# A change to a kernel

A Trainium2 kernel in raw Bass. Each change is traced through the code before it is run; then its result is given, and at the end why.

## The inputs

From the reference program:

~~~python
D_MODEL = 2048
BATCH = 1
SEQ = 256
DEPTH = 2
ROPE_THETA = 10000.0
RMS_EPS = 1e-6
DIFF_SUBLN_EPS = 1e-5
A_HEAD_DIM = 128
A_HEADS = D_MODEL // 256
A_WIDTH = A_HEADS * A_HEAD_DIM
MOBA_BLOCK = 256
MOBA_TOPK = 3
MOBA_Q_CHUNK = 64
B_HEAD_DIM = 128
B_HEADS = D_MODEL // 512
B_WIDTH = 2 * B_HEADS * B_HEAD_DIM
DENSE_Q_BLOCK = 128
EVEN_IN = 3 * A_WIDTH + 3 * B_WIDTH
EVEN_OUT = A_WIDTH + B_WIDTH
C_HEAD_DIM = 64
C_Q_HEADS = D_MODEL // C_HEAD_DIM
C_KV_HEADS = C_Q_HEADS // 8
C_WINDOW = 128
C_Q_WIDTH = C_Q_HEADS * C_HEAD_DIM
C_KV_WIDTH = C_KV_HEADS * C_HEAD_DIM
ODD_IN = C_Q_WIDTH + 2 * C_KV_WIDTH
FFN_HIDDEN = -(-8 * D_MODEL // (3 * 256)) * 256
N_EVEN = (DEPTH + 1) // 2
N_ODD = DEPTH // 2
N_MOD = 6
kernel_name = "hybrid_moba_diff_swa_adaln_trunk"
_drawn_inputs = setup_inputs
def setup_inputs(seed: int = 0) -> dict:
    key = jax.random.key(seed)
    ks = jax.random.split(key, 17)
    def nrm(k, shape, s):
        return jax.random.normal(k, shape, jnp.float32) * s
    return {
        "x": nrm(ks[0], (BATCH, SEQ, D_MODEL), 1.0),
        "c": nrm(ks[1], (BATCH, D_MODEL), 1.0),
        "ada_w": nrm(ks[2], (DEPTH, D_MODEL, N_MOD * D_MODEL), 0.5 * D_MODEL ** -0.5),
        "ada_b": nrm(ks[3], (DEPTH, N_MOD * D_MODEL), 0.02),
        "ab_w_in": nrm(ks[4], (N_EVEN, D_MODEL, EVEN_IN), D_MODEL ** -0.5),
        "ab_w_out": nrm(ks[5], (N_EVEN, EVEN_OUT, D_MODEL), EVEN_OUT ** -0.5),
        "diff_lambda": nrm(ks[6], (N_EVEN, 4, B_HEAD_DIM), 0.1),
        "diff_subln": 1.0 + nrm(ks[7], (N_EVEN, 2 * B_HEAD_DIM), 0.02),
        "swa_w_in": nrm(ks[8], (N_ODD, D_MODEL, ODD_IN), D_MODEL ** -0.5),
        "swa_b_in": nrm(ks[9], (N_ODD, ODD_IN), 0.02),
        "swa_w_out": nrm(ks[10], (N_ODD, C_Q_WIDTH, D_MODEL), C_Q_WIDTH ** -0.5),
        "swa_b_out": nrm(ks[11], (N_ODD, D_MODEL), 0.02),
        "swa_sinks": nrm(ks[12], (N_ODD, C_Q_HEADS), 0.5),
        "ffn_w_in": nrm(ks[13], (DEPTH, D_MODEL, 2 * FFN_HIDDEN), D_MODEL ** -0.5),
        "ffn_w_out": nrm(ks[14], (DEPTH, FFN_HIDDEN, D_MODEL), FFN_HIDDEN ** -0.5),
        "final_norm": 1.0 + nrm(ks[15], (D_MODEL,), 0.02),
    }
def setup_inputs(seed=0):
    import zlib
    import numpy as np
    out = dict(_drawn_inputs(seed))
    spreads = {}
    factors = {'diff_subln': 8.0,
     'swa_b_in': 8.0,
     'swa_b_out': 8.0,
     'swa_sinks': 8.0,
     'final_norm': 2.741}
    for name, (base, spread) in spreads.items():
        noise = np.random.default_rng([zlib.crc32(name.encode()), seed]).standard_normal(out[name].shape)
        drawn = base * np.exp(spread * noise) if base else spread * noise
        out[name] = jnp.asarray(drawn.astype(out[name].dtype))
    for name, factor in factors.items():
        out[name] = (out[name] * factor).astype(out[name].dtype)
    return out
~~~

## The kernel

This version passes the check below. Parts that the changes do not touch are left out, as marked.

~~~python
from contextlib import ExitStack
import numpy as np
import concourse.bass as bass
from concourse import mybir
ALU = mybir.AluOpType
ACT = mybir.ActivationFunctionType
F32 = mybir.dt.float32
F32R = mybir.dt.float32r
BF16 = mybir.dt.bfloat16
AX_X = mybir.AxisListType.X
ds = bass.ds
P = 128
D = 2048
SEQ = 256
TT = SEQ // P
NT = 512
KT = D // P
# ... lines 18 to 23 left out
ADA_RAW = 2
# ... lines 25 to 30 left out
MASKED = -1e30
# ... lines 32 to 37 left out
    def __init__(self, prev, n, blocks, pairs, ada, src=None, src0=0, evacs=None, lag=0, tiles_at=None):
# ... lines 39 to 41 left out
        self.src, self.src0 = src, src0
# ... lines 43 to 61 left out
        last = max(u for u in range(self.quads) if u % RAW == t % RAW)
# ... lines 63 to 86 left out
AB_PE = {0: "scores", 4: "pT01", 6: "pT23", 8: "out", 11: "yT"}
AB_ACT = {4: "exps", 8: "copy0", 10: "copy2", 12: "norm", 15: "hi"}
AB_DVE = {4: "tops", 5: "recip", 8: "copy1", 10: "copy3", 12: "y", 15: "lo"}
# ... lines 90 to 98 stand in the diff
AB_K_AT = (4, 22, 20, 20)
AB0_SLOT = (1, 2, 0)
C_LAST = 8 * 5 + 12
# ... lines 102 to 110 left out
def c_base(w):
    return 8 * (w // 2) + 12 + 4 * (w % 2)
def heads_before(u, kind):
    return {"A": 4 * u, "B": 2 * u + 4, "C": 4 * u - 4}[kind]
def kernel_program(nc, T):
# ... lines 116 to 142 left out
    with ExitStack() as ctx:
        def sb(name, shape, dt=F32):
            return ctx.enter_context(nc.sbuf_tensor(name, shape, dt))
        def sem(name):
            return ctx.enter_context(nc.semaphore(name))
# ... lines 148 to 150 left out
        hT_hi = sb("hT_hi", [P, KT, SEQ], F32R)
        hT_lo = sb("hT_lo", [P, KT, SEQ], F32R)
# ... lines 153 to 155 left out
        ada_raw = sb("ada_raw", [P, ADA_RAW, 4, NT])
        spare = sb("spare", [P, 2048])
        cond = sb("cond", [P, D])
        work = sb("work", [P, 4096])
        gate = sb("gate", [P, D])
# ... lines 161 to 168 stand in the diff
        sinks = sb("sinks", [P, 32])
        ada_bias = sb("ada_bias", [P, 2, 6, KT])
        mod = sb("mod", [P, 2, 6, KT])
        ssq = sb("ssq", [P, 8])
# ... lines 173 to 175 left out
        top = sb("top", [P, TT, 4])
        negtop = sb("negtop", [P, TT, 4])
        den = sb("den", [P, TT, 4])
        rden = sb("rden", [P, 2, TT, 4])
# ... lines 180 to 182 left out
        ps = ctx.enter_context(nc.psum_tensor("ps", [P, 8 * 512], F32))
        def bank(b, n=1):
            return ps[:, b * 512:(b + n) * 512]
        nat = work[:, 0:1024].rearrange("p (t n) -> p t n", t=TT)
        nat_k = work[:, 2048:3072].rearrange("p (t n) -> p t n", t=TT)
        qT = work[:, 1024:2048].rearrange("p (h s) -> p h s", h=4)
        y = work[:, 1024:2048].rearrange("p (t n) -> p t n", t=TT)
# ... lines 190 to 202 stand in the diff
        upd = work[:, 2048:3072].rearrange("p (t n) -> p t n", t=TT)
        bias_o = ada_raw[:, 0, 3, :]
        half_c = [ada_raw[:, 0, 1:3, :]] + [work[:, a:a + 1024].rearrange("p (t n) -> p t n", t=TT) for a in (2048, 3072, 0)]
        xg = ada_raw[:, :, :, :].rearrange("p s a n -> p s (a n)")
# ... lines 207 to 210 left out
        masks, lam_prod, lam_rows = work[:, 1024:1280], work[:, 1280:1536], work[:, 1536:2048]
# ... lines 212 to 266 left out
        qT_copied = sem("qT_copied")
        kT_done = sem("kT_done")
        kT_copied = sem("kT_copied")
# ... lines 270 to 275 stand in the diff
        pT_dve = sem("pT_copied_dve")
        o_done = sem("o_done")
        sub_sq = sem("subln_square_done")
# ... lines 279 to 281 left out
        yT_done = sem("yT_done")
        yTh_done = sem("yT_hi_done")
        yTl_done = sem("yT_lo_done")
# ... lines 285 to 296 left out
        def _(sp):
# ... lines 298 to 307 left out
            def weights(ph, i, t):
                sp.wait_ge(lo_ready, LO_CREDIT + 2 * (ph.quad(i, t) - ph.raw_distance(t) + 1))
                sp.dma_start(raw[:, t % RAW, :, :].rearrange("p a n -> p (a n)"),
                             T[ph.src][ph.src0 + i * ph.quads + t]).then_inc(raw_landed[t % RAW], 16)
# ... lines 312 to 335 left out
            for t in range(TT):
                for h, done in ((1, out_dve), (0, out_act)):
                    sp.wait_ge(done, t + 1)
                    half = slice(h * (D // 2), (h + 1) * (D // 2))
# ... lines 340 to 371 left out
        def _(act):
            def hi(ph, i, p):
# ... lines 374 to 386 left out
            def final_half(t):
                act.wait_ge(inverse_final, t + 1)
                nc.scalar.activation(xn[:, t, 0:D // 2], xg[:, t, 0:D // 2], ACT.Copy,
                                     scale=rstd[:, t:t + 1]).then_inc(out_act, 1)
# ... lines 391 to 406 left out
            def normalise_last(n):
                act.wait_ge(rstd_last, n)
                for c in range(2, 4):
                    nc.scalar.activation(xn[:, 1, c * NT:(c + 1) * NT], x[:, 1, c * NT:(c + 1) * NT], ACT.Copy,
                                         scale=rstd[:, 1:2]).then_inc(xn_act, 1)
            def norm_out(n, nxt):
                shift, scale = mod[:, n // 2, 3 * (n % 2), :], mod[:, n // 2, 3 * (n % 2) + 1, :]
                def modulate(c):
                    act.wait_ge(xT_done, 4 * (n - 1) + c + 1)
                    for k in range(2):
                        kt = 4 * c + k
                        o = ps[:, kt * SEQ:(kt + 1) * SEQ]
                        last = nc.scalar.activation(o, o, ACT.Identity, bias=shift[:, kt:kt + 1],
                                                    scale=scale[:, kt:kt + 1])
                    last.then_inc(mod_act, 1)
                def halve(b, banks):
# ... lines 423 to 426 left out
                    nc.scalar.activation(xT_hi[:, 2 * b:2 * (b + banks), :],
                                         bank(b, banks).rearrange("p (k s) -> p k s", s=SEQ), ACT.Copy).then_inc(xh_done, 1)
# ... lines 429 to 441 left out
            def gate_row(n):
                act.wait_ge(gate_spread, n + 1)
                nc.scalar.activation(gate[:, D // 2:D], bank(6, 2), ACT.Copy).then_inc(gate_copied_act, 1)
            def copy_qT(u):
                act.wait_ge(qT_done, u + 1)
                nc.scalar.activation(qT, bank(4, 2).rearrange("p (h s) -> p h s", h=4), ACT.Copy).then_inc(qT_copied, 1)
            def copy_kT(u):
                act.wait_ge(kT_done, u + 1)
                nc.scalar.activation(kT, bank(6, 2).rearrange("p (h s) -> p h s", h=4), ACT.Copy).then_inc(kT_copied, 1)
            def copy_v(u):
                act.wait_ge(pair_used, UNIT[u][0].used(UNIT[u][1], 2) if u else USED_CREDIT + AB0.pair(0, 22))
                nc.scalar.activation(v_ab, bank(2 * (u % 2) if u else 2, 2).rearrange("p (t n) -> p t n", t=TT),
                                     ACT.Copy).then_inc(v_copied, 1)
            def exps(u, scale, pr, c=False):
                act.wait_ge(top_done, u + 1)
                if c:
# ... lines 458 to 472 stand in the diff
                for t in range(TT):
                    for h in range(2):
                        last = nc.scalar.activation(y[:, t, 256 * h:256 * h + 256],
                                                    ps[:, (4 + t) * 512 + 256 * h:(4 + t) * 512 + 256 * h + 256],
# ... lines 477 to 480 left out
            def y_hi(u, at, n, b):
                act.wait_ge(yT_done, u + 1)
                nc.scalar.activation(hT_hi[:, ds(at, n), :], ps[:, b * 512:b * 512 + n * SEQ].rearrange("p (k s) -> p k s", k=n),
                                     ACT.Copy).then_inc(yTh_done, 1)
# ... lines 485 to 487 left out
            nc.scalar.activation(cond[:, 0:D // 2], bank(0, 2), ACT.Copy).then_inc(cond_half, 1)
# ... lines 489 to 496 left out
            def normalise(c):
                for t in range(TT):
                    last = nc.scalar.activation(xn[:, t, c * NT:(c + 1) * NT], x[:, t, c * NT:(c + 1) * NT], ACT.Copy,
                                                scale=rstd[:, t:t + 1])
                last.then_inc(xn_done, 1)
            normalise(0)
            for j in range(8):
# ... lines 504 to 507 left out
                for k in range(2):
                    kt = 2 * j + k
                    o = ps[:, (6 + j % 2) * 512 + k * SEQ:(6 + j % 2) * 512 + (k + 1) * SEQ]
                    last = nc.scalar.activation(o, o, ACT.Identity, bias=mod[:, 0, 0, kt:kt + 1],
                                                scale=mod[:, 0, 1, kt:kt + 1])
                last.then_inc(x0m_done, 1)
                act.wait_ge(x0m_done, j + 1)
                nc.scalar.activation(xT_hi[:, 2 * j:2 * j + 2, :], bank(6 + j % 2).rearrange("p (k s) -> p k s", k=2),
                                     ACT.Copy).then_inc(x0h_done, 1)
# ... lines 517 to 573 left out
            def ffn(layer):
# ... lines 575 to 582 left out
                def hidden_hi(h0, j, b):
                    act.wait_ge(hidT_done, HT_CREDIT + h0 + j + 1)
                    nc.scalar.activation(hT_hi[:, ds(2 * j, 2), :], bank(4 + b).rearrange("p (k s) -> p k s", k=2),
                                         ACT.Copy).then_inc(hTh_done, 1)
# ... lines 587 to 618 left out
            to_norm(2, FFN[0][2][1], C_KV)
            for p in range(AHEAD, 8):
                hi(C_KV, 0, p)
            def c_stages(g):
                for w in range(C_UNITS):
                    u, stage = 4 + w, C_ACT.get(g - c_base(w))
                    pr = probs_c[w % 2]
# ... lines 626 to 641 stand in the diff
                            act.wait_ge(qT_done, 5 + 2 * c + half)
                            nc.scalar.activation(qT[:, 2 * half:2 * half + 2, :],
                                                 bank(2).rearrange("p (h s) -> p h s", h=2), ACT.Copy).then_inc(qT_copied, 1)
# ... lines 645 to 661 left out
        def _(dve):
            tt = nc.vector.tensor_tensor
            stt = nc.vector.scalar_tensor_tensor
            def lo(ph, i, p):
                dve.wait_ge(hi_ready, ph.pair(i, p) + 1)
                tt(w_lo[:, p % PAIRS, :, :], raw[:, (p // 2) % RAW, 2 * (p % 2):2 * (p % 2) + 2, :],
                   w_hi[:, p % PAIRS, :, :].bitcast(F32), ALU.subtract).then_inc(lo_ready, 1)
# ... lines 669 to 681 left out
            def with_bias(layer, vec, n):
                dve.drain()
                tt(mod[:, layer, vec:vec + n, :], mod[:, layer, vec:vec + n, :], ada_bias[:, layer, vec:vec + n, :],
                   ALU.add).then_inc(mods_ready, 1)
            def gate_row(n):
                dve.wait_ge(gate_spread, n + 1)
                nc.vector.tensor_copy(gate[:, 0:D // 2], bank(4, 2)).then_inc(gate_copied, 1)
                dve.drain()
            def first_norm():
                dve.wait_ge(ssq_done, 1)
                nc.vector.tensor_reduce(ssq[:, 0:2], squares[:, :, :], AX_X, ALU.add)
                dve.drain()
                nc.vector.tensor_scalar(ssq[:, 2:4], ssq[:, 0:2], 1.0 / D, RMS_EPS, ALU.mult, ALU.add).then_inc(ms_done, 1)
                dve.wait_ge(root_done, 1)
                nc.vector.reciprocal(rstd[:, 0:2], rstd[:, 2:4]).then_inc(rstd_done, 1)
                dve.drain()
# ... lines 698 to 732 left out
            def times_final(j):
                j = slice(j * NT, (j + 1) * NT)
                dve.drain()
                tt(xg[:, :, j], x[:, :, j], spare[:, j].unsqueeze(1).broadcast_to([P, TT, NT]), ALU.mult)
            def final_norm(used):
                j = slice((NB - 1) * NT, NB * NT)
                for t in range(TT):
                    last_update(4, t, used)
                    dve.drain()
# ... lines 742 to 744 left out
                    nc.vector.tensor_scalar(xn[:, t, D // 2:D], xg[:, t, D // 2:D], rstd[:, t:t + 1], None,
                                            ALU.mult).then_inc(out_dve, 1)
            def norm_out(n, nxt):
                shift, scale = mod[:, n // 2, 3 * (n % 2), :], mod[:, n // 2, 3 * (n % 2) + 1, :]
# ... lines 749 to 755 left out
                def rest(at, b, banks):
                    dve.wait_ge(xh_done, 5 * (n - 1) + at + 1)
                    tt(xT_lo[:, 2 * b:2 * (b + banks), :], bank(b, banks).rearrange("p (k s) -> p k s", s=SEQ),
                       xT_hi[:, 2 * b:2 * (b + banks), :].bitcast(F32), ALU.subtract).then_inc(xl_done, 1)
# ... lines 760 to 771 left out
            def rope(dst, src, table, t, heads, d):
                half = d // 2
                cos = table[:, t, 0, :].unsqueeze(1)
                sin = table[:, t, 1, :].unsqueeze(1)
                tmp = rope_t[:, 0:heads * d].rearrange("p (h d) -> p h d", h=heads)
                tt(tmp[:, :, 0:half], src[:, :, half:d], sin[:, :, 0:half].broadcast_to([P, heads, half]), ALU.mult)
                tt(tmp[:, :, half:d], src[:, :, 0:half], sin[:, :, half:d].broadcast_to([P, heads, half]), ALU.mult)
                tt(dst, src, cos.broadcast_to([P, heads, d]), ALU.mult)
                dve.drain()
                last = tt(dst, dst, tmp, ALU.add)
                return last
            def ab_rope(i, b):
# ... lines 784 to 787 left out
                dst, slot = nat_k if b else nat, (i + b) % 2 if i else AB0_SLOT[b + 1]
                for t in range(TT):
                    last = rope(dst[:, t, :].rearrange("p (h d) -> p h d", h=4),
                                bank(2 * slot + t).rearrange("p (h d) -> p h d", h=4), rope_ab, t, 4, 128)
                    dve.drain()
                nc.vector.engine_nop().then_inc(evacuated, 1)
# ... lines 794 to 800 stand in the diff
                    nc.vector.tensor_scalar(negtop[:, :, :], top[:, :, :], -scale, None, ALU.mult).then_inc(top_done, 1)
                    return
                sink = sinks[:, ds(c_at, 4)]
                for t in range(TT):
                    stt(out=top[:, t, :], in0=top[:, t, :], scalar=scale, in1=sink, op0=ALU.mult, op1=ALU.max)
                dve.drain()
# ... lines 807 to 819 stand in the diff
                    nc.vector.tensor_scalar(rden[:, 0, :, 2 * h + 1], rden[:, 0, :, 2 * h + 1], lam[:, 0:1], None, ALU.mult)
                    for t in range(TT):
                        w = probs[:, 2 * h, 128 * t:128 + 256 * t]
                        nc.vector.tensor_scalar(w, w, rden[:, 0, t, 2 * h:2 * h + 1], None, ALU.mult)
                dve.drain()
                for h in range(2):
                    for t in range(TT):
                        w = probs[:, 2 * h, 128 * t:128 + 256 * t]
                        last = stt(out=w, in0=probs[:, 2 * h + 1, 128 * t:128 + 256 * t],
                                   scalar=rden[:, 0, t, 2 * h + 1:2 * h + 2], in1=w, op0=ALU.mult, op1=ALU.add)
                last.then_inc(w_done, 1)
# ... lines 831 to 839 stand in the diff
                    dve.wait_ge(sub_root, u - 1)
                    nc.vector.reciprocal(rstd[:, 4:8], rstd[:, 4:8])
                    dve.drain()
                    nc.vector.tensor_scalar(rstd[:, 4:8], rstd[:, 4:8], 1.0 - LAMBDA_INIT, None, ALU.mult)
                    dve.drain()
                    for t in range(TT):
                        for h in range(2):
                            last = stt(out=y[:, t, 256 * h:256 * h + 256],
                                       in0=ps[:, (4 + t) * 512 + 256 * h:(4 + t) * 512 + 256 * h + 256],
                                       scalar=rstd[:, 4 + 2 * t + h:5 + 2 * t + h], in1=subln[:, :],
# ... lines 850 to 859 stand in the diff
                tt(hT_lo[:, ds(at, n), :], ps[:, b * 512:b * 512 + n * SEQ].rearrange("p (k s) -> p k s", k=n),
                   hT_hi[:, ds(at, n), :].bitcast(F32), ALU.subtract).then_inc(yTl_done, 1)
            def scale_bias():
# ... lines 863 to 866 left out
            def setup():
                dve.wait_ge(s_const, 16 * CONSTS)
                lv = lam_rows.rearrange("p (a b n) -> p a b n", a=2, b=2)
# ... lines 870 to 877 stand in the diff
            nc.vector.tensor_copy(cond[:, D // 2:D], bank(2, 2))
            dve.wait_ge(cond_half, 1)
            dve.drain()
            def residue(j):
                dve.wait_ge(x0h_done, j + 1)
                tt(xT_lo[:, 2 * j:2 * j + 2, :], bank(6 + j % 2).rearrange("p (k s) -> p k s", k=2),
                   xT_hi[:, 2 * j:2 * j + 2, :].bitcast(F32), ALU.subtract).then_inc(x0l_done, 1)
            for j in range(8):
# ... lines 886 to 899 left out
                dve.drain()
                pair_mods = mod[:, 0, 0:2, 2 * j:2 * j + 2]
                tt(pair_mods, pair_mods, ada_bias[:, 0, 0:2, 2 * j:2 * j + 2], ALU.add).then_inc(mods_ready, 1)
# ... lines 903 to 907 left out
            def ab_stage(stage, u, kind):
                B = kind == "B"
# ... lines 910 to 921 left out
            def ab(i, prev):
                for n in range(24):
# ... lines 924 to 927 left out
                    if i == 1 and n == 3:
                        dve.wait_ge(lam_exp, 1)
                        tt(lam[:, 0:1], lam[:, 3:4], lam[:, 2:3], ALU.subtract)
                        dve.drain()
# ... lines 932 to 950 left out
            def update(j, b, used, gates=0):
# ... lines 952 to 954 left out
                src = bank(2 * b, 2).rearrange("p (t n) -> p t n", t=TT)
# ... lines 956 to 982 left out
            def ffn(layer):
                h0 = 22 * layer
                def gated(ph, h0, j, b):
                    dve.wait_ge(silu_done, h0 + j + 1)
                    dve.wait_ge(hidT_done, h0 + j + 1)
                    tt(hid[:, b, :, :], bank(2 * b, 2).rearrange("p (t n) -> p t n", t=TT)[:, :, HB:2 * HB],
                       silu[:, b, :, :], ALU.mult).then_inc(evacuated, 1)
                def hidden_lo(h0, j, b):
                    dve.wait_ge(hTh_done, h0 + j + 1)
                    tt(hT_lo[:, ds(2 * j, 2), :], bank(4 + b).rearrange("p (k s) -> p k s", k=2),
                       hT_hi[:, ds(2 * j, 2), :].bitcast(F32), ALU.subtract).then_inc(hTl_done, 1)
# ... lines 994 to 1038 left out
                    h0 += 2 * fin.n
            to_norm(1, FFN[0][0][0], USED_CREDIT + AB_OUT.pair(0, 32), (0, 3, 2))
            ffn(0)
# ... lines 1042 to 1048 stand in the diff
                tt(q_c, bank(2 if c == 1 else 0, 2).rearrange("p (t n) -> p t n", t=TT),
                   bias_c.unsqueeze(1).broadcast_to([P, TT, NT]), ALU.add).then_inc(evacuated, 1)
                dve.drain()
            def first_half(b):
                dve.wait_ge(pair_used, USED_CREDIT + C_OUT.pair(0, 4 * b + 4))
                dve.wait_ge(bo_landed, 16 * (b + 1))
                dve.drain()
                tt(half_c[b], bank(0, 2).rearrange("p (t n) -> p t n", t=TT),
# ... lines 1057 to 1065 stand in the diff
                if g == 2:
                    biased(C_KV, 0, 0)
                elif g < 35 and evac:
                    biased(C_Q, g // 8 - 1, g // 8)
                elif evac:
                    first_half((g - 38) // 4)
                for w in range(C_UNITS):
                    u, stage = 4 + w, C_DVE.get(g - c_base(w))
# ... lines 1074 to 1089 stand in the diff
                            dve.wait_ge(kT_done, 5)
                        for t in range(TT):
                            last = rope(nat[:, t, :].rearrange("p (h d) -> p h d", h=8),
                                        q_c[:, t, :].rearrange("p (h d) -> p h d", h=8), rope_c, t, 8, 64)
                            if t == 0:
                                dve.drain()
                        last.then_inc(roped, 1)
                if g == 3:
                    c_keys()
# ... lines 1099 to 1102 left out
            def both_halves(b):
                dve.wait_ge(pair_used, USED_CREDIT + C_OUT.pair(0, 4 * b + 20))
                h = half_c[b]
                dve.drain()
                tt(h, bank(2 * (b % 2), 2).rearrange("p (t n) -> p t n", t=TT), h, ALU.add)
                dve.drain()
                tt(h, h, gate[:, ds(b * NT, NT)].unsqueeze(1).broadcast_to([P, TT, NT]), ALU.mult)
                dve.drain()
                xs = x[:, :, ds(b * NT, NT)]
                tt(xs, xs, h, ALU.add).then_inc(evacuated, 1)
            def into_x(b):
# ... lines 1114 to 1116 left out
                dve.drain()
                tt(x[:, :, j], x[:, :, j], h, ALU.add)
                dve.drain()
            for n in range(32):
# ... lines 1121 to 1128 left out
                if n == 30:
                    dve.drain()
# ... lines 1131 to 1135 left out
        def _(pe):
            mm = nc.tensor.matmul
            def tr(out, in_):
                return nc.tensor.transpose(out, in_, ident[:, :])
# ... lines 1140 to 1215 left out
            def k_transposes(i):
                pe.wait_ge(roped, 2 * i + 2)
                for h in range(4):
                    for t in range(TT):
# ... lines 1220 to 1236 stand in the diff
                last.then_inc(pT_done, 1)
            def outputs(pTs, v, o0, o1):
                for h, pT in enumerate(pTs):
                    mm(o0(h), pT[:, 0:P], v(h, 0), start=True, stop=True)
                for h, pT in enumerate(pTs):
                    mm(o1(h), pT[:, P:2 * P], v(h, 0), start=True, stop=False)
                    last = mm(o1(h), pT[:, 2 * P:3 * P], v(h, 1), start=False, stop=True)
                last.then_inc(o_done, 1)
            def y_transposes(u, src, n, b):
                pe.wait_ge(y_done, u + 1)
                for k in range(n):
                    for t in range(TT):
                        last = tr(ps[:, b * 512 + k * SEQ + t * P:b * 512 + k * SEQ + (t + 1) * P],
                                  src[:, t, k * P:(k + 1) * P])
                last.then_inc(yT_done, 1)
# ... lines 1252 to 1264 left out
            def ab_stage(stage, u, kind):
                B = kind == "B"
                if stage == "scores":
                    if u == 0:
# ... lines 1269 to 1275 stand in the diff
                    else:
                        pe.wait_ge(probs_done, u + 1)
                    p_transposes(probs[:, 0, :], 7)
                    p_transposes(probs[:, 2 if B else 1, :], 6)
                if stage == "pT23" and not B:
                    pe.wait_ge(pT_act, 2 * u + 1)
                    p_transposes(probs[:, 2, :], 7)
                    pe.wait_ge(pT_dve, 2 * u + 1)
                    p_transposes(probs[:, 3, :], 6)
                if stage == "out":
                    done = u + 3 if B else 2 * u + 2
                    pe.wait_ge(pT_act, done)
                    pe.wait_ge(pT_dve, done)
# ... lines 1289 to 1295 left out
            def ab(i, prev):
                for b in range(3):
# ... lines 1298 to 1301 left out
                    for p in range(8):
# ... lines 1303 to 1311 left out
                        if n == AB_K_AT[i]:
                            pe.wait_ge(yTl_done, i)
# ... lines 1314 to 1317 left out
            for n, (b, p) in enumerate(AB_OUT_ORDER[:28]):
# ... lines 1319 to 1322 left out
                if n == 12:
                    pe.wait_ge(yTl_done, 4)
# ... lines 1325 to 1381 left out
                    h0 += 2 * fin.n
            ffn(0, 1)
            norm_blocks(2, FFN[0][2][1])
# ... lines 1385 to 1426 stand in the diff
                    return
                for c in range(4):
                    for half, at in ((0, 2), (1, 6)):
                        if g == 8 * (c + 1) + at:
                            pe.wait_ge(roped, 10 + c)
                            if c:
                                pe.wait_ge(pT_dve, 2 * (4 + 2 * c - 2 + half))
                            for h in range(2):
                                for t in range(TT):
                                    last = tr(bank(2)[:, h * SEQ + t * P:h * SEQ + (t + 1) * P],
                                              nat[:, t, (2 * half + h) * P:(2 * half + h + 1) * P])
                            last.then_inc(qT_done, 1)
            for c in range(4):
                for p in range(8):
                    if p == 0:
                        if c:
                            c_stages(8 * c, 1)
                        pe.wait_ge(evacuated, C_Q.block(c, 0) + (2 if c > 1 else 1))
                    pair(C_Q, c, 0, p, c == 0, xT_hi, xT_lo)
                    c_stages(8 * c + p, 0 if c == 0 or p else 2)
            for n, (b, p) in enumerate(C_OUT_ORDER[:28]):
                g, k, late = 32 + n, p % 4, n >= 16
# ... lines 1449 to 1454 stand in the diff
                if b == 0:
                    pe.wait_ge(yTl_done, 5 + p)
                pair(C_OUT, 0, b, p, b % 2 if late else 0, hT_hi, hT_lo, q=n, ps0=4 * late, ps1=4 + 4 * late)
                c_stages(g, 0 if k else 2)
            pe.wait_ge(gate_copied, 3)
            pe.wait_ge(gate_copied_act, 3)
            pe.wait_ge(evacuated, EVAC_CREDIT + C_OUT.block0 + 6)
            token_tiles(C_OUT, 0, 3, 1, hT_hi, hT_lo, 28, 4, first=True)
            norm_blocks(3, C_OUT)
            ffn(1, 3)
# ... lines 1465 to 1475 left out
def layouts(i):
# ... lines 1477 to 1491 left out
    masks = np.concatenate([np.where(key <= query, 0.0, MASKED), np.where(key > query, 0.0, MASKED)], 1)
# ... lines 1493 to 1495 left out
    return {
# ... lines 1497 to 1503 left out
        "swa_out": quads(i["swa_w_out"][0], NB)[[4 * b + p // 2 for b, p in C_OUT_ORDER if p % 2 == 0]],
        "swa_b_in": i["swa_b_in"].reshape(5, NT)[[4, 0, 1, 2, 3]],
        "swa_b_out": i["swa_b_out"].reshape(NB, NT),
# ... lines 1507 to 1513 stand in the diff
        "masks": masks.astype(np.float32),
        "rope_ab": rope_table(128),
        "rope_c": rope_table(64),
# ... lines 1517 to 1529 left out
~~~

## The check

Each version is built for the chip and then run in the instruction-level simulator with its race detector on. The run must end, and the outputs must be finite and agree with the reference within bounds. A version can fail by a data race, a semaphore race, a deadlock, NaN or inf, wrong values, a read of memory that it has not written, or a refusal by the build. The simulator fills memory that was never written with NaN and refuses most reads of bytes that still belong to an earlier tile. The race detector takes semaphore waits and drains, with what follows from them, as order. Queue order serves between TensorE's matmuls and transposes, except in the row-tile case below; on another engine it does not order a compute instruction's write after an earlier compute instruction's read, whatever the distance. It also counts as data races, when nothing orders them, two engines on one PSUM bank and 32-partition quadrant, reads included; two matmuls from different row tiles of one tiling mode into one bank and quadrant; and two Pool instructions in which different Q7 cores both read or both write the same 16 partitions, the cores being counted from each operand's start partition. A wait on an engine's compute instruction covers its earlier compute instructions. Most reads of SBUF or PSUM bytes last written under another tensor's name are refused, padding included.

## Change 1, to the kernel above

~~~diff
--- before.py
+++ after.py
@@ -90,9 +90,9 @@
 TAIL_PE = {0: "scores", 4: "pT01", 6: "out", 9: "yT"}
 TAIL_ACT = {4: "exps", 8: "copy0", 10: "norm", 13: "hi"}
 TAIL_DVE = {3: "tops", 8: "copy1", 13: "lo"}
-C_PE = {0: "scores", 3: "pT01", 4: "pT23", 6: "out", 7: "yT"}
-C_ACT = {4: "exps", 7: "copy0", 8: "copy2", 11: "hi"}
-C_DVE = {4: "tops", 6: "recip", 7: "copy1", 8: "copy3", 9: "y", 11: "lo"}
+C_PE = {0: "scores", 3: "pT01", 4: "pT23", 6: "out"}
+C_ACT = {4: "exps", 7: "copy0", 8: "copy2", 10: "hi"}
+C_DVE = {4: "tops", 6: "scale", 7: "copy1", 8: "copy3", 10: "lo"}
 C_UNITS = 8
 AB_LATER = (0, 5, 1, 0)
 AB_Q_AT = (2, 17, 13, 12)
@@ -161,8 +161,8 @@
         ident = sb("ident", [P, P])
         ident_b = sb("ident_b", [P, P], BF16)
         c_cols = sb("c_cols", [P, KT])
-        mask_own = sb("mask_own", [P, P], BF16)
-        mask_prev = sb("mask_prev", [P, P], BF16)
+        mask_c = sb("mask_c", [P, 2, P], BF16)
+        mask_prev, mask_own = mask_c[:, 0, :], mask_c[:, 1, :]
         rope_ab = sb("rope_ab", [P, TT, 2, 128])
         rope_c = sb("rope_c", [P, TT, 2, 64])
         subln = sb("subln", [P, 256])
@@ -190,13 +190,13 @@
         kT = work[:, 2048:3072].rearrange("p (h s) -> p h s", h=4)
         v_ab = work[:, 3072:4096].rearrange("p (t n) -> p t n", t=TT)
         q_c = v_ab
-        y_c = ada_raw[:, 0, 0, :].rearrange("p (t n) -> p t n", t=TT)
-        k_c = work[:, 0:2048].rearrange("p (t g e n) -> p t g e n", t=TT, g=4, e=2)
+        k_c = work[:, 0:1024].rearrange("p (t g n) -> p t g n", t=TT, g=4)
         bias_c = work[:, 2048:2560]
         probs = gate[:, 0:1536].rearrange("p (h n) -> p h n", h=4)
         probs_c = [probs, ada_raw[:, 1, 1:4, :].rearrange("p a n -> p (a n)").rearrange("p (h n) -> p h n", h=4)]
         rope_t = gate[:, 1536:2048]
-        kT_c = spare[:, :].rearrange("p (g s) -> p g s", g=8)
+        kT_c = spare[:, 0:1024].rearrange("p (g s) -> p g s", g=4)
+        yT_c = ps[:, 6 * 512:8 * 512].rearrange("p (k n) -> p k n", k=2)[:, :, SEQ:2 * SEQ]
         v_c = ada_raw[:, 1, 0, :].rearrange("p (t n) -> p t n", t=TT)
         silu = work[:, 0:1024].rearrange("p (b t n) -> p b t n", b=2, t=TT)
         hid = work[:, 1024:2048].rearrange("p (b t n) -> p b t n", b=2, t=TT)
@@ -270,6 +270,7 @@
         scores_done = sem("scores_done")
         top_done = sem("top_done")
         probs_done = sem("probs_done")
+        probs_scaled = sem("c_probs_scaled")
         w_done = sem("w_done")
         pT_done = sem("pT_done")
         pT_act = sem("pT_copied_act")
@@ -458,15 +459,15 @@
                     nc.scalar.activation(sinke[:, :, :], sinkd[:, :, :], ACT.Exp)
                 for t in range(TT):
                     for h in range(4):
-                        src = ps[:, 4 * 512 + 256 * h:4 * 512 + 256 * h + 256] if t else \
-                            ps[:, 6 * 512 + 128 * h:6 * 512 + 128 * h + 128]
+                        at0 = (6 + h // 2) * 512 + 128 * (h % 2) if c else 6 * 512 + 128 * h
+                        src = ps[:, 4 * 512 + 256 * h:4 * 512 + 256 * h + 256] if t else ps[:, at0:at0 + 128]
                         last = nc.scalar.activation(pr[:, h, 128 * t:128 + 256 * t], src, ACT.Exp,
                                                     bias=negtop[:, t, h:h + 1], scale=scale,
                                                     accum_out=den[:, t, h:h + 1])
                 last.then_inc(probs_done, 1)
-            def copy_pT(dst, done):
+            def copy_pT(dst, done, b=7):
                 act.wait_ge(pT_done, done)
-                nc.scalar.activation(dst, bank(7)[:, 0:384], ACT.Copy).then_inc(pT_act, 1)
+                nc.scalar.activation(dst, bank(b)[:, 0:384], ACT.Copy).then_inc(pT_act, 1)
             def sub_norm(u):
                 act.wait_ge(o_done, u + 1)
                 act.wait_ge(y_done, u)
@@ -626,16 +627,15 @@
                     if stage == "exps":
                         exps(u, 64 ** -0.5, pr, c=True)
                     if stage == "copy0":
-                        copy_pT(pr[:, 0, :], heads_before(u, "C") + 1)
+                        copy_pT(pr[:, 0, :], heads_before(u, "C") + 1, 3)
                     if stage == "copy2":
-                        copy_pT(pr[:, 2, :], heads_before(u, "C") + 3)
+                        copy_pT(pr[:, 1, :], heads_before(u, "C") + 3, 3)
                     if stage == "hi":
-                        y_hi(u, 2 * w, 2, 3)
+                        act.wait_ge(yT_done, u + 1)
+                        nc.scalar.activation(hT_hi[:, 2 * w:2 * w + 2, :], yT_c, ACT.Copy).then_inc(yTh_done, 1)
                 if g == 11:
                     act.wait_ge(kT_done, 5)
-                    nc.scalar.activation(kT_c[:, 0:4, :], bank(4, 2).rearrange("p (g s) -> p g s", g=4), ACT.Copy)
-                    nc.scalar.activation(kT_c[:, 4:8, :], bank(6, 2).rearrange("p (g s) -> p g s", g=4),
-                                         ACT.Copy).then_inc(kT_copied, 1)
+                    nc.scalar.activation(kT_c, bank(4, 2).rearrange("p (g s) -> p g s", g=4), ACT.Copy).then_inc(kT_copied, 1)
                 for c in range(4):
                     for half, at in ((0, 6), (1, 10)):
                         if g == 8 * (c + 1) + at:
@@ -794,7 +794,12 @@
                 nc.vector.engine_nop().then_inc(roped, 1)
             def tops(u, scale, c_at=None):
                 dve.wait_ge(scores_done, u + 1)
-                nc.vector.tensor_reduce(top[:, 0, :], bank(6).rearrange("p (h s) -> p h s", h=4), AX_X, ALU.max)
+                if c_at is None:
+                    nc.vector.tensor_reduce(top[:, 0, :], bank(6).rearrange("p (h s) -> p h s", h=4), AX_X, ALU.max)
+                else:
+                    s0 = ps[:, 6 * 512:8 * 512].rearrange("p (e n) -> p e n", e=2)[:, :, 0:256]
+                    nc.vector.tensor_reduce(top[:, 0, :].rearrange("p (e i) -> p e i", e=2),
+                                            s0.rearrange("p e (i s) -> p e i s", i=2), AX_X, ALU.max)
                 nc.vector.tensor_reduce(top[:, 1, :], bank(4, 2).rearrange("p (h s) -> p h s", h=4), AX_X, ALU.max)
                 dve.drain()
                 if c_at is None:
@@ -807,13 +812,22 @@
                 for t in range(TT):
                     tt(sinkd[:, t, :], sink, top[:, t, :], ALU.subtract)
                 nc.vector.tensor_scalar(negtop[:, :, :], top[:, :, :], -1.0, None, ALU.mult).then_inc(top_done, 1)
-            def recip(u, r=0, c=False):
+            def recip(u, c=False):
                 dve.wait_ge(probs_done, u + 1)
                 if c:
                     tt(den[:, :, :], den[:, :, :], sinke[:, :, :], ALU.add)
                     dve.drain()
-                nc.vector.reciprocal(rden[:, r, :, :], den[:, :, :])
-                dve.drain()
+                nc.vector.reciprocal(rden[:, 0, :, :], den[:, :, :])
+                dve.drain()
+            def scale_probs(u, pr):
+                recip(u, c=True)
+                heads = pr.rearrange("p (e i) n -> p e i n", e=2)
+                by = rden[:, 0, :, :].rearrange("p t (e i) -> p t e i", e=2)
+                for i in range(2):
+                    for t in range(TT):
+                        w = heads[:, :, i, 128 * t:128 + 256 * t]
+                        last = tt(w, w, by[:, t, :, i].unsqueeze(2).broadcast_to([P, 2, 128 + 128 * t]), ALU.mult)
+                    last.then_inc(probs_scaled, 1)
             def combine(u):
                 recip(u)
                 for h in range(2):
@@ -831,9 +845,8 @@
             def copy_pT(dst, done, b):
                 dve.wait_ge(pT_done, done)
                 nc.vector.tensor_copy(dst, bank(b)[:, 0:384]).then_inc(pT_dve, 1)
-            def y_out(u, kind, r=0):
+            def y_out(u, kind):
                 dve.wait_ge(o_done, u + 1)
-                n, d = (4, 64) if kind == "C" else (4, 128)
                 if kind == "B":
                     dve.wait_ge(sub_sq, u - 1)
                     nc.vector.tensor_scalar(ssq[:, 4:8], ssq[:, 4:8], 1.0 / 256, SUBLN_EPS, ALU.mult, ALU.add).then_inc(sub_ms, 1)
@@ -850,10 +863,9 @@
                                        op0=ALU.mult, op1=ALU.mult)
                 else:
                     for t in range(TT):
-                        src = bank(4 + t) if kind == "A" else bank(3)[:, 256 * t:256 * t + 256]
-                        dst = y[:, t, :] if kind == "A" else y_c[:, t, 0:256]
-                        last = tt(dst.rearrange("p (h d) -> p h d", h=n), src.rearrange("p (h d) -> p h d", h=n),
-                                  rden[:, r, t, :].unsqueeze(2).broadcast_to([P, n, d]), ALU.mult)
+                        last = tt(y[:, t, :].rearrange("p (h d) -> p h d", h=4),
+                                  bank(4 + t).rearrange("p (h d) -> p h d", h=4),
+                                  rden[:, 0, t, :].unsqueeze(2).broadcast_to([P, 4, 128]), ALU.mult)
                 last.then_inc(y_done, 1)
             def y_lo(u, at, n, b):
                 dve.wait_ge(yTh_done, u + 1)
@@ -870,8 +882,8 @@
                 prod = lam_prod.rearrange("p (a n) -> p a n", a=2)
                 tt(prod, lv[:, :, 0, :], lv[:, :, 1, :], ALU.mult)
                 nc.vector.tensor_copy(ident_b[:, :], ident[:, :])
-                nc.vector.tensor_copy(mask_own[:, :], masks[:, 0:128])
-                nc.vector.tensor_copy(mask_prev[:, :], masks[:, 128:256])
+                nc.vector.tensor_copy(mask_own, masks[:, 0:128])
+                nc.vector.tensor_copy(mask_prev, masks[:, 128:256])
                 dve.drain()
                 nc.vector.tensor_reduce(lam[:, 0:2], prod, AX_X, ALU.add).then_inc(s_setup, 1)
             dve.wait_ge(cond_spread, 1)
@@ -1042,7 +1054,6 @@
             to_norm(2, C_KV, USED_CREDIT + 2 * C_KV.quad0, (1, 0, 3))
             for p in range(AHEAD, 8):
                 lo(C_KV, 0, p)
-            nc.vector.memset(work[:, 0:2048], 0.0)
             def biased(ph, i, c):
                 dve.wait_ge(pair_used, ph.used(i, 0))
                 dve.wait_ge(bias_landed, 16 * (c + 1))
@@ -1057,9 +1068,9 @@
                    bias_o.unsqueeze(1).broadcast_to([P, TT, NT]), ALU.add).then_inc(evacuated, 1)
             def c_keys():
                 for t in range(TT):
-                    rope(k_c[:, t, :, 0, 0:64], q_c[:, t, 0:256].rearrange("p (h d) -> p h d", h=4), rope_c, t, 4, 64)
+                    rope(k_c[:, t, :, 0:64], q_c[:, t, 0:256].rearrange("p (h d) -> p h d", h=4), rope_c, t, 4, 64)
                     dve.drain()
-                    nc.vector.tensor_copy(k_c[:, t, :, 1, 64:128], k_c[:, t, :, 0, 0:64])
+                    nc.vector.tensor_copy(k_c[:, t, :, 64:128], k_c[:, t, :, 0:64])
                 nc.vector.tensor_copy(v_c, q_c[:, :, 256:512]).then_inc(roped, 1)
             def c_stages(g):
                 evac = g in (2, 10, 18, 26, 34, 38, 42, 46, 50)
@@ -1074,16 +1085,16 @@
                     pr = probs_c[w % 2]
                     if stage == "tops":
                         tops(u, 64 ** -0.5, c_at=4 * w)
-                    if stage == "recip":
-                        recip(u, w % 2, c=True)
+                    if stage == "scale":
+                        scale_probs(u, pr)
                     if stage == "copy1":
-                        copy_pT(pr[:, 1, :], heads_before(u, "C") + 2, 2)
+                        copy_pT(pr[:, 2, :], heads_before(u, "C") + 2, 2)
                     if stage == "copy3":
                         copy_pT(pr[:, 3, :], heads_before(u, "C") + 4, 2)
-                    if stage == "y":
-                        y_out(u, "C", w % 2)
                     if stage == "lo":
-                        y_lo(u, 2 * w, 2, 3)
+                        dve.wait_ge(yTh_done, u + 1)
+                        tt(hT_lo[:, 2 * w:2 * w + 2, :], yT_c, hT_hi[:, 2 * w:2 * w + 2, :].bitcast(F32),
+                           ALU.subtract).then_inc(yTl_done, 1)
                 for c in range(4):
                     if g == 8 * (c + 1) + 3:
                         if c == 0:
@@ -1220,17 +1231,38 @@
                         last = tr(ps[:, 6 * 512 + h * SEQ + t * P:6 * 512 + h * SEQ + (t + 1) * P],
                                   nat_k[:, t, h * P:(h + 1) * P])
                 last.then_inc(kT_done, 1)
-            def scores(q, k, prev_mask):
+            def scores(q, k):
                 for h in range(4):
                     s0 = ps[:, 6 * 512 + h * P:6 * 512 + (h + 1) * P]
                     s1 = 4 * 512 + h * SEQ
-                    mm(s0, ident_b[:, :], mask_own[:, :], start=True, stop=False)
+                    mm(s0, ident_b[:, :], mask_own, start=True, stop=False)
                     mm(s0, q(h)[:, 0:P], k(h)[:, 0:P], start=False, stop=True)
                     mm(ps[:, s1:s1 + SEQ], q(h)[:, P:SEQ], k(h)[:, 0:SEQ], start=True, stop=False)
-                    if prev_mask:
-                        mm(ps[:, s1:s1 + P], ident_b[:, :], mask_prev[:, :], start=False, stop=False)
-                    last = mm(ps[:, s1 + P:s1 + SEQ], ident_b[:, :], mask_own[:, :], start=False, stop=True)
+                    last = mm(ps[:, s1 + P:s1 + SEQ], ident_b[:, :], mask_own, start=False, stop=True)
                 last.then_inc(scores_done, 1)
+            def c_scores(half, c):
+                for e in range(2):
+                    mm(bank(4 + e).rearrange("p (i n) -> p i n", i=2), ident_b[:, :],
+                       mask_c[:, :, :].rearrange("p a s -> p (a s)").unsqueeze(1).broadcast_to([P, 2, SEQ]), start=True, stop=False)
+                    mm(bank(6 + e)[:, 0:2 * P].rearrange("p (i n) -> p i n", i=2), ident_b[:, :],
+                       mask_own.unsqueeze(1).broadcast_to([P, 2, P]), start=True, stop=False)
+                for i in range(2):
+                    for e in range(2):
+                        r = slice(64 * e, 64 * e + 64)
+                        mm(bank(6 + e)[:, i * P:(i + 1) * P], qT[r, 2 * half + i, 0:P], kT_c[r, c, 0:P],
+                           start=False, stop=i == 1)
+                    for e in range(2):
+                        r = slice(64 * e, 64 * e + 64)
+                        last = mm(bank(4 + e)[:, i * SEQ:(i + 1) * SEQ], qT[r, 2 * half + i, P:SEQ], kT_c[r, c, :],
+                                  start=False, stop=i == 1)
+                last.then_inc(scores_done, 1)
+            def c_outputs(pr, v):
+                for i in range(2):
+                    for e in range(2):
+                        mm(yT_c[64 * e:64 * e + 64, i, :], v(0), pr[:, 2 * e + i, 0:SEQ], start=True, stop=False)
+                    for e in range(2):
+                        last = mm(yT_c[64 * e:64 * e + 64, i, P:SEQ], v(1), pr[:, 2 * e + i, SEQ:3 * P], start=False, stop=True)
+                last.then_inc(yT_done, 1)
             def p_transposes(src, b):
                 for k in range(3):
                     last = tr(bank(b)[:, k * P:(k + 1) * P], src[:, k * P:(k + 1) * P])
@@ -1269,7 +1301,7 @@
                         pe.wait_ge(s_setup, 1)
                     pe.wait_ge(qT_copied, u + 1)
                     pe.wait_ge(kT_copied, u + 1)
-                    scores(lambda h: qT[:, h, :], lambda h: kT[:, h, :], False)
+                    scores(lambda h: qT[:, h, :], lambda h: kT[:, h, :])
                 if stage == "pT01":
                     if B:
                         pe.wait_ge(w_done, u - 1)
@@ -1385,42 +1417,37 @@
             blocks(C_KV, xT_hi, xT_lo, x_at=2)
             def c_key_transposes():
                 pe.wait_ge(roped, 9)
-                for k in range(8):
+                for k in range(4):
                     for t in range(TT):
-                        last = tr(ps[:, 4 * 512 + k * SEQ + t * P:4 * 512 + k * SEQ + (t + 1) * P],
-                                  k_c[:, t, k // 2, k % 2, :])
+                        last = tr(ps[:, 4 * 512 + k * SEQ + t * P:4 * 512 + k * SEQ + (t + 1) * P], k_c[:, t, k, :])
                 last.then_inc(kT_done, 1)
             def c_stages(g, part=0):
                 for w in range(C_UNITS):
                     u, c, half, stage = 4 + w, w // 2, w % 2, C_PE.get(g - c_base(w))
-                    if w == C_UNITS - 1:
-                        stage = "yT" if g == 48 else None if stage == "yT" else stage
                     if part and part != (1 if stage == "scores" else 2):
                         continue
                     pr = probs_c[half]
                     if stage == "scores":
                         pe.wait_ge(qT_copied, 5 + w)
                         pe.wait_ge(kT_copied, 5)
-                        scores(lambda h: qT[:, 2 * half + h // 2, :], lambda h: kT_c[:, 2 * c + h % 2, :], True)
+                        pe.wait_ge(probs_done, u)
+                        c_scores(half, c)
                     if stage == "pT01":
-                        pe.wait_ge(probs_done, u + 1)
-                        p_transposes(pr[:, 0, :], 7)
+                        pe.wait_ge(probs_scaled, 2 * w + 1)
+                        p_transposes(pr[:, 0, :], 3)
                         pe.wait_ge(qT_copied, 4 + min(w + 2, C_UNITS))
-                        p_transposes(pr[:, 1, :], 2)
+                        p_transposes(pr[:, 2, :], 2)
                     if stage == "pT23":
+                        pe.wait_ge(probs_scaled, 2 * w + 2)
                         pe.wait_ge(pT_act, 2 * u - 1)
-                        p_transposes(pr[:, 2, :], 7)
+                        p_transposes(pr[:, 1, :], 3)
                         pe.wait_ge(pT_dve, 2 * u - 1)
                         p_transposes(pr[:, 3, :], 2)
                     if stage == "out":
                         pe.wait_ge(pT_act, 2 * u)
                         pe.wait_ge(pT_dve, 2 * u)
                         pe.wait_ge(yTl_done, u)
-                        outputs([pr[:, h, :] for h in range(4)], lambda h, t: v_c[:, t, 64 * c:64 * c + 64],
-                                lambda h: bank(3)[:, 64 * h:64 * h + 64],
-                                lambda h: bank(3)[:, 256 + 64 * h:256 + 64 * h + 64])
-                    if stage == "yT":
-                        y_transposes(u, y_c, 2, 3)
+                        c_outputs(pr, lambda t: v_c[:, t, 64 * c:64 * c + 64])
                 if part == 1:
                     if g == 8:
                         c_key_transposes()
@@ -1449,6 +1476,7 @@
                 if k == 0:
                     c_stages(g, 1)
                 if n == 16:
+                    pe.wait_ge(yTl_done, 4 + C_UNITS)
                     spread_gate(2, G1[1])
                 if k == 0 and n != 20:
                     pe.wait_ge(evacuated, EVAC_CREDIT + C_OUT.block0 + (4 + max(b - 1, 0) if late else b))
@@ -1507,7 +1535,7 @@
         "ffn_in": np.concatenate(ffn_in),
         "ffn_out": np.concatenate(ffn_out),
         "subln": i["diff_subln"].reshape(256),
-        "sinks": i["swa_sinks"].reshape(32),
+        "sinks": i["swa_sinks"].reshape(8, 2, 2).transpose(0, 2, 1).reshape(32),
         "lam": i["diff_lambda"].reshape(512),
         "final_norm": i["final_norm"],
         "ident": np.eye(P, dtype=np.float32),
~~~

### Trace

1. The hunks, in order.
- Tables: C_PE loses "yT"; "hi" and "lo" move to offset 10; DVE "recip" and "y" give way to "scale".
- `mask_c` [P,2,128] bf16 holds both masks.
- `k_c` = work[0:1024], `kT_c` = spare[0:1024], `yT_c` = columns 256:512 of banks 6 and 7; `y_c` goes.
- New semaphore `probs_scaled`.
- ACT: `exps` reads tile 0 from banks 6 and 7; copies read bank 3; "hi" reads `yT_c`; one `kT_c` copy.
- DVE: `tops` reads banks 6 and 7; `scale_probs` is new; the memset goes; `c_keys` duplicates keys; copy1 fills `pr[:,2]`; "lo" reads `yT_c`.
- PE: `c_scores` with 64-row operands, `c_outputs` with 64-partition outputs, 4 key transposes, transposes into banks 3 and 2, new waits on `probs_done`, `probs_scaled`, `yTl_done`.
- Host: `sinks` permuted.

2. Schedule. c_base = 12, 16, 20, ..., 40, that is 12+4w. With b = c_base(w):
- PE: scores b, pT01 b+3, pT23 b+4, out b+6.
- ACT: exps b+4, copy0 b+7, copy2 b+8, hi b+10.
- DVE: tops b+4, scale b+6, copy1 b+7, copy3 b+8, lo b+10.

At one g the loop takes lower w first. At `p == 0` and `k == 0` part 1 (scores) is issued before part 2. All b are multiples of 4: b = 16, 24, 32, 36, 40 take the part-1 path; b = 12, 20, 28 have p = 4, part 0, where pT23(w-1) precedes scores(w).

3. Written before read. With the memset gone, `c_keys` writes `k_c[:, t, :, 0:64]`, drains, then copies to 64:128, so all 1024 columns are written. The closing `roped` increment covers those copies. The four transposes fill banks 4 and 5 (k·256 + t·128 up to 1024), which the single `kT_c` copy reads. `mask_c` halves are both written in `setup`. `yT_c[64e:64e+64, i, :]` covers all 128 partitions and 256 columns for i = 0, 1. Nothing unwritten is read.

4. Head mapping. `qT[r, 2*half+i]` is head 4w+2i+e. Tile 0 lands in bank 6+e at i·128, tile 1 in bank 4+e at i·256. `exps` with `at0 = (6 + h // 2) * 512 + 128 * (h % 2)` gives h = 2e+i, and 256·h for tile 1 gives the same. `sinks` position 4w+2e+i holds the original 4w+2i+e. `c_outputs` puts head (e,i) in chunk 2w+i, partitions 64e, feature 64·(4w+2i+e). After transposition `pr` columns are [k0,q0], [k0,q1], [k1,q1], which matches 0:256 with `v(0)` and 256:384 with `v(1)` into `P:SEQ`. The mask order prev|own fits keys 0:128 and 128:256. The indices agree.

5. Accumulation bits. The Trainium skill, "PSUM — Partial Sum Buffer", states that a first matmul clears the bits of the whole bank on the quadrants it writes. In `c_scores` each bank gets exactly one `start=True`, the mask, and it writes every column that is added to later. In `c_outputs` e=0 writes quadrants 0–1 and e=1 quadrants 2–3 of bank 6+i, so the second start leaves the first group's bits set. Clearing touches bits only, so score data in columns 0:256 stay. Sums come out right.

6. Row tiles. Row tile e writes only banks 6+e and 4+e, so the two 64-row tiles never share a bank. `lhsT` and `rhs` start on the same partition, 0 or 64. The mask matmuls are of the full tiling mode and outside that rule. Closed.

7. Counts. `probs_scaled` rises twice per unit: 2w+1 after i=0 (heads 0, 2), 2w+2 after i=1 (heads 1, 3), as pT01 and pT23 use them. `pT_done` order is pr0, pr2, pr1, pr3; for u=4 `heads_before` = 12, so 13 → bank 3 (ACT, pr0), 14 → bank 2 (DVE, pr2), 15 → pr1, 16 → pr3. `yT_done` still rises once per unit. Is there a cycle? out(0) at g=18 follows scores(1) at g=16, which needs exps(0) only. scale(1) at DVE g=22 follows lo(0), which needs hi(0) at ACT g=22, behind exps(1) at g=20, which needs tops(1) at g=20. All are earlier, so this chain does not loop.

8. Banks 6 and 7 are now shared between scores (columns 0:256) and `yT_c` (256:512). The same page states that two engines on one bank and quadrant collide even at disjoint columns. Accessors: PE scores(w) at b and out(w) at b+6; DVE tops b+4, lo b+10; ACT exps b+4, hi b+10.
- out(w) against exps(w+1): ACT issues copy2(w) at g=b+8 and then exps(w+1) at the same g, lower w first.
- out(w) waits `pT_act >= 2u`, which is copy2(w): u=4 gives 8, after 6 from the first layer plus 2. That covers ACT up to copy2(w), not exps(w+1).
- `pT_dve >= 2u` is copy3(w), issued before tops(w+1) at g=b+8, so tops(w+1) is not covered either.

9. Numbers for w=0. PE order: scores(0) g12, pT01(0) g15, scores(1) g16, pT23(0) g16, out(0) g18, pT01(1) g19. DVE: copy3(0) g20, tops(1) g20. `tops` waits only `scores_done >= 6`, raised by scores(1) at PE g16, before out(0). copy3(0) waited `pT_done >= 16`, which is pT23(0), also before out(0). So DVE knows nothing of out(0) when tops(1) reads `ps[:, 6*512:8*512]` columns 0:256. In the other direction out(0) waits `pT_act >= 8`, `pT_dve >= 8` and `yTl_done >= 4`. The last is the fourth unit of the first layer, long past. `top_done` and `probs_done >= 6` are not waited on. Both become ready once copy3(0) completes: PE writes banks 6 and 7 on all quadrants while DVE reads banks 6 and 7 on all partitions. Nothing orders the pair.

10. Could a wait in `pair` close it? Between g16 and g18 PE runs weight pairs of C_Q block c=2, whose lines are left out. DVE issues `lo` work among its stages, but those pairs precede out(0) and need weights split ahead; `evacuated` at g=16 is waited before pT23(0), on which copy3(0) depends, so it cannot stem from after tops(1). The printed lines give no edge. exps(1) on ACT follows `top_done` only and is likewise unordered with out(0). In the old code out wrote bank 3, apart from the score banks.

11. Remaining places. scores(w+2) against hi(w) and lo(w): scores(2) at PE g20 waits `probs_done >= 6` (exps(1), ACT g20) and `qT_copied >= 7`, the ACT copy at g = 16+6 = 22, issued after hi(0); lo(0) on DVE g22 follows hi(0) and is not covered by that wait, a second possible bank conflict on 6 and 7. scale(w) writes `rden` after reads by scale(w-1), with the drain in `recip` between them. den reuse: exps(w+1) waits `top_done`, which follows scale(w) on DVE. `yTl_done >= 12` before `spread_gate` is met by lo(7) at g=50 on DVE, which needs only out(7) at PE g46.

12. Forecast. Values, counts and written ranges hold. The first fault is out(0) writing `yT_c` in banks 6 and 7 with no order against tops(1) and exps(1), missing on every schedule and repeated for each unit. The lo(w) against scores(w+2) conflict comes after it. A PSUM bank race is expected.

Verdict before the run: it fails with a data race (chance of passing: 12 in 100).

### Result

The version failed with a data race.

~~~text
PsumBankConflict: PSUM bank conflict (core 0): PE WRITE(ps) and the earlier DVE READ(ps) both use PSUM bank 6, partitions 0-31, and nothing orders them: the earlier instruction is DVE instruction #952 and engine PE is only synchronized with DVE instructions through #951.
Prior Instruction I-6289 : DVE TensorReduce wait:S[scores_done]>=6 out=[dt.float32@top_set:[[8, 128], [1, 4]]] in=[dt.float32@ps_set+3072:[[4096, 128], [512, 2], [128, 2], [1, 128]]] op=AluOpType.max axis=AxisListType.X 
Current Instruction I-12688 :  PE Matmult wait:S[yT_lo_done]>=4 out=[dt.float32@ps_set+3328:[[4096, 64], [1, 256]]] in=[dt.float32@gate_set:[[2048, 128], [1, 256]], dt.float32@ada_raw_set+2048:[[4096, 128], [1, 64]]] start_tensor_calc=True stop_tensor_calc=False tile_size=(128, 64) tile_position=(0, 0) 
~~~

## Trying a fix

Steps 8 and 9 found this: DVE #952 is `tops(1)` reading bank 6, the matmul is `out(0)`, and PE knows DVE only through #951. `out(w)` must wait for `exps(w+1)`, which also covers `tops(w+1)` through `top_done`.

~~~diff
--- before.py
+++ after.py
@@ -1448,4 +1448,5 @@
                         pe.wait_ge(pT_dve, 2 * u)
                         pe.wait_ge(yTl_done, u)
+                        pe.wait_ge(probs_done, min(u + 2, 4 + C_UNITS))
                         c_outputs(pr, lambda t: v_c[:, t, 64 * c:64 * c + 64])
                 if part == 1:
~~~

`exps(w+1)` raises `probs_done` to u + 2; the cap of 12 serves the last unit. It needs only `scores(w+1)`, earlier on PE, and shares its step with `copy2(w)`, already awaited, so no cycle appears. `scores(w+2)` against `lo(w)` looks closed: `pT01(w+1)` waits for `scale(w+1)`, issued after `lo(w)`. The remaining risk is a later fault the first one hid, in the tail or the left-out lines. Chance of passing: 77 in 100.

The patched version passed the check.

The run confirms that the added `probs_done` wait orders `out(w)` after `tops(w+1)` and `exps(w+1)` without a deadlock; a chip was not tried. It cures the fault, giving up `out(w)` running before or beside them. The forecast's "needs only" is too narrow: `exps(w+1)` also waits `top_done` and follows `copy2(w)`. A `yT_done >= u` wait in the C branch of `tops` looks like another place; not run.

## Why change 1 failed

The deciding rule is in the Trainium skill, "PSUM — Partial Sum Buffer": two engines on one bank and quadrant need an order, even at disjoint columns. Before the change "out" wrote `bank(3)`, apart from the score banks, so its waits on the copies and on `yTl_done >= u` sufficed.

By that page, an overlap on a chip raises `PSUM_COLLISION` (status 1004) and corrupts reads; not run.

The trace in hindsight. Step 9 decided it, naming the reported pair.
- Steps 1 and 3, "4 key transposes" and "The four transposes": `c_key_transposes` issues eight, four values of `k` by two of `t`; the 1024 columns are right.
- Step 7, "needs exps(0) only": scores(1) also waits `qT_copied >= 6` and `kT_copied >= 5`.
- Steps 11 and 12, "a second possible bank conflict": pT01(1) at g19 precedes scores(2) and waits `probs_scaled >= 3`, raised by scale(1), issued after lo(0) at g22; the pair is ordered. The patched version passed with no wait added there.
- Step 11, "needs only out(7)": lo(7) waits `yTh_done >= 12` and follows `first_half(3)`.
- Step 12, "repeated for each unit": w = 0 to 6; w=7 has no following `tops`.

Step 10 rested on the left-out `pair`; the message settles that it adds no order. Step 2's g=32, 36, 40 rested on the left-out `C_OUT_ORDER`. No run tested exps(1) against out(0) alone: the patch orders both readers at once.

To carry over. When a matmul output moves into free columns of a PSUM bank that another stage of a software pipeline uses, list every access to that bank by step, those of the next unit included. For each pair on different engines that meets in a 32-partition quadrant of that bank, find the wait or chain of waits that covers it in one direction or the other.
